# A change to a kernel

A Trainium2 kernel in Tile. Each change is traced through the code before it is run; then its result is given, and at the end why.

## The inputs

From the reference program:

~~~python
D_MODEL = 1024
BATCH = 1
SEQ = 512
DEPTH = 2
DEC_BATCH = 1
DEC_SEQ = 1024
PAST_LEN = 128
CONV_WIDTH = D_MODEL // 2
CONV_GROUPS = 8
CONV_K = 31
FOURIER_WIDTH = D_MODEL // 2
FOURIER_GROUPS = 4
FOURIER_GROUP_DIM = FOURIER_WIDTH // FOURIER_GROUPS
SHORT_WIDTH = D_MODEL
SHORT_GROUPS = 16
SHORT_K = 3
EPS = 1e-6
N_EVEN = (DEPTH + 1) // 2
N_ODD = DEPTH // 2
IN_EVEN = 2 * CONV_WIDTH + FOURIER_WIDTH + CONV_WIDTH + FOURIER_WIDTH
IN_ODD = 4 * SHORT_WIDTH
MIX_EVEN = CONV_WIDTH + FOURIER_WIDTH
kernel_name = "hybrid_conformer_fnet_shortconv_encoder"
_drawn_inputs = setup_inputs
def setup_inputs(seed: int = 0) -> dict:
    key = jax.random.key(seed)
    ks = jax.random.split(key, 20)
    f32 = jnp.float32
    nrm = lambda k, shape, scale: jax.random.normal(k, shape, f32) * scale
    return {
        "x_prompt": nrm(ks[0], (BATCH, SEQ, D_MODEL), 1.0),
        "x_sample": nrm(ks[1], (DEC_BATCH, DEC_SEQ, D_MODEL), 1.0),
        "ev_norm": 1.0 + nrm(ks[2], (N_EVEN, D_MODEL), 0.02),
        "ev_w_in": nrm(ks[3], (N_EVEN, D_MODEL, IN_EVEN), D_MODEL ** -0.5),
        "ev_conv_w": nrm(ks[4], (N_EVEN, CONV_K, CONV_WIDTH), CONV_K ** -0.5),
        "ev_conv_b": nrm(ks[5], (N_EVEN, CONV_WIDTH), 0.02),
        "ev_ln_g": 1.0 + nrm(ks[6], (N_EVEN, CONV_WIDTH), 0.02),
        "ev_ln_b": nrm(ks[7], (N_EVEN, CONV_WIDTH), 0.02),
        "ev_w_four": nrm(ks[8], (N_EVEN, FOURIER_GROUPS, FOURIER_GROUP_DIM, FOURIER_GROUP_DIM), FOURIER_GROUP_DIM ** -0.5),
        "ev_w_out": nrm(ks[9], (N_EVEN, MIX_EVEN, D_MODEL), MIX_EVEN ** -0.5),
        "od_norm": 1.0 + nrm(ks[10], (N_ODD, D_MODEL), 0.02),
        "od_w_in": nrm(ks[11], (N_ODD, D_MODEL, IN_ODD), D_MODEL ** -0.5),
        "od_conv_w": nrm(ks[12], (N_ODD, SHORT_K, SHORT_WIDTH), SHORT_K ** -0.5),
        "od_conv_b": nrm(ks[13], (N_ODD, SHORT_WIDTH), 0.02),
        "od_w_out": nrm(ks[14], (N_ODD, SHORT_WIDTH, D_MODEL), SHORT_WIDTH ** -0.5),
        "final_norm": 1.0 + nrm(ks[15], (D_MODEL,), 0.02),
    }
def setup_inputs(seed=0):
    import zlib
    import numpy as np
    out = dict(_drawn_inputs(seed))
    spreads = {}
    factors = {'ev_norm': 3.976,
     'ev_conv_b': 4.745,
     'ev_ln_g': 7.57,
     'ev_ln_b': 8.0,
     'od_norm': 3.038,
     'od_conv_b': 24.499,
     'final_norm': 8.178}
    for name, (base, spread) in spreads.items():
        noise = np.random.default_rng([zlib.crc32(name.encode()), seed]).standard_normal(out[name].shape)
        drawn = base * np.exp(spread * noise) if base else spread * noise
        out[name] = __import__('jax').numpy.asarray(drawn.astype(out[name].dtype))
    for name, factor in factors.items():
        out[name] = (out[name] * factor).astype(out[name].dtype)
    return out
~~~

## The kernel

This version passes the check below. Parts that the changes do not touch are left out, as marked.

~~~python
import math
from contextlib import ExitStack
import concourse.bass as bass
import concourse.tile as tile
from concourse import mybir
from concourse._compat import with_exitstack
F32 = mybir.dt.float32
F32R = mybir.dt.float32r
I32 = mybir.dt.int32
AF = mybir.ActivationFunctionType
ALU = mybir.AluOpType
NOSYNC = mybir.DependencyInfo(mybir.DependencyClass.NoSync, mybir.DependencyReason.DATA)
P = 128
CH = 512
HF = 256
D = 1024
KD = D // P
EPS = 1e-6
CK = 31
# ... lines 20 to 26 left out
PC_N2 = PC_N1 + 8
PC_N3 = PC_N2 + 8
PC_SW = PC_N3 + 8
PC_SB = PC_SW + 24
# ... lines 31 to 35 left out
class Seq:
    def __init__(self, tag, length, x, out):
        self.tag = tag
        self.T = length
        self.nc = length // CH
        self.x = x
        self.out = out
        self.parts = self.nc
        self.a = []
        self.az = [[None] * 4 for _ in range(self.nc)]
        self.y1 = [[None] * KD for _ in range(self.nc)]
        self.y2 = [[None] * KD for _ in range(self.nc)]
        self.x1 = [[None] * KD for _ in range(self.nc)]
        self.sm2 = [None] * self.nc
        self.r = None
@with_exitstack
def encoder(ctx: ExitStack, tc: tile.TileContext, xp, xs, w1, w1o, w2, w2o, wf4, par, cst, cdft, dft, outp, outs):
# ... lines 53 to 57 left out
    dram = ctx.enter_context(tc.tile_pool(name="dram", bufs=1, space=bass.MemoryType.DRAM))
    uid = [0]
    def nm(s):
        uid[0] += 1
        return f"{s}_{uid[0]}"
    def pg(tag, s, dt=F32):
        return pool.tile([P, CH], dt, name=nm(s), tag=tag, bufs=BUFS[tag])
    def dp(s, width):
        return pool.tile([P, width], F32, name=nm(s), tag="dp", bufs=4)
    def sm(s, width=4, dt=F32):
        return pool.tile([P, width], dt, name=nm(s), tag="sm", bufs=12)
    def ps(s):
        return psum.tile([P, CH], F32, name=nm(s), tag="mm", bufs=4)
    def ps_st(s, width=CH):
        return psum.tile([P, width], F32, name=nm(s), tag="st", bufs=2)
    S = Seq("s", 1024, xs, outs)
    Q = Seq("p", 512, xp, outp)
# ... lines 75 to 78 left out
    nyq = cpool.tile([P, 2], F32R, name="nyq")
    ident = cst_sb[:, CC_ID:CC_ID + P]
    alt = cst_sb[:, CC_ALT:CC_ALT + HF]
    def col(i):
        return par_sb[:, i:i + 1]
    def tt(out, a, b, op, eng=nc.vector):
        return eng.tensor_tensor(out=out, in0=a, in1=b, op=op)
    def split(src, tag, s, eng=nc.vector):
        hi = pg(tag, s + "h", F32R)
        lo = pg(tag, s + "l", F32R)
# ... lines 89 to 129 stand in the diff
        hh, hl, lh = (wh, 0), (wh, 1), (wl, 0)
        ks = range(KD)
        if kind == 0:
            seq = [(t, k) for t in (hh, hl, lh) for k in ks]
        elif kind == 1:
            seq = [(t, k) for k in ks for t in (hh, hl, lh)]
        else:
            seq = [(t, k) for k in ks for t in (hh, hl)] + [(lh, k) for k in ks]
        width = cols.stop - cols.start
        for n, ((a, b), k) in enumerate(seq):
# ... lines 140 to 142 left out
    def project_pair(ws, act):
        outs = [ps("pa"), ps("pb")]
        for k in range(KD):
            for out, (wh, wl) in zip(outs, ws):
                for n, (a, b) in enumerate(((wh, 0), (wh, 1), (wl, 0))):
                    nc.tensor.matmul(out, a[k], act[k][b], start=(k == 0 and n == 0), stop=(k == KD - 1 and n == 2))
        return outs
    def inv_sqrt(v, n):
# ... lines 151 to 154 left out
        nc.vector.tensor_scalar(out=yn.bitcast(I32), in0=sh, scalar1=-1.0, scalar2=float(MAGIC),
                                op0=ALU.mult, op1=ALU.add)
        for _ in range(3):
            tt(t, yn, yn, ALU.mult)
# ... lines 159 to 161 left out
    def rstd_bcast(acc, n, width=CH):
        nb = width // P
        with tc.high_priority():
# ... lines 165 to 168 left out
            nc.vector.tensor_scalar(out=v[:, 0:nb], in0=cs[:, 0:nb], scalar1=1.0 / n, scalar2=EPS,
                                    op0=ALU.mult, op1=ALU.add)
# ... lines 171 to 173 left out
            tt(yl[:, 0:nb], y[:, 0:nb], yh[:, 0:nb].bitcast(F32), ALU.subtract)
            dh, dl = pg("dg", "dh", F32R), pg("dg", "dl", F32R)
            for b in range(nb):
                sl = slice(b * P, (b + 1) * P)
                nc.vector.tensor_scalar(out=dh[:, sl], in0=ident, scalar1=yh[:, b:b + 1].bitcast(F32),
                                        scalar2=None, op0=ALU.mult)
                nc.scalar.activation(dl[:, sl], ident, AF.Copy, scale=yl[:, b:b + 1])
# ... lines 181 to 184 left out
    class SqSum:
        def __init__(self, width=CH, tag="SQ"):
            self.acc = None
            self.tag = tag
            self.w = width
        def add(self, x):
            if self.acc is None:
                self.acc = pg("acc", "acc")[:, 0:self.w]
                return nc.scalar.activation(self.acc, x, AF.Square), None
            sq = pg(self.tag, "sq")[:, 0:self.w]
            return nc.scalar.activation(sq, x, AF.Square), tt(self.acc, self.acc, sq, ALU.add)
    def norm_apply(xt, r, gcol, on_pool=(), tag="H"):
        res = []
# ... lines 198 to 204 stand in the diff
        for k in ks:
            x = pg("F", "x")
            nc.sync.dma_start(x, seq.x[k, c])
            xt.append(x)
        return xt
    def norm_in(seq, c):
        xt = load_x(seq, c)
        acc = SqSum()
        for x in xt:
            acc.add(x)
        return norm_apply(xt, rstd_bcast(acc.acc, D), PC_N1, (3, 7) if c else ())
    def norm_late(seq, xt):
        res = []
        for k in range(KD):
            hi, lo = pg("H", "rh", F32R), pg("H", "rl", F32R)
            hi_i = nc.scalar.activation(hi, xt[k], AF.Copy, scale=col(PC_N1 + k))
            lo_i = nc.vector.scalar_tensor_tensor(out=lo, in0=xt[k], scalar=col(PC_N1 + k), in1=hi.bitcast(F32),
                                                  op0=ALU.mult, op1=ALU.subtract)
            res.append((hi, lo))
        return res, hi_i, lo_i
    def norm_late_r(seq, xt, hi_i, lo_i):
        acc = SqSum()
        for x in xt:
            i, j = acc.add(x)
            order(i, hi_i)
            if j is not None:
                order(j, lo_i)
        r = rstd_bcast(acc.acc, D)
        seq.r = pg("acc", "rq")
        nc.scalar.copy(seq.r, r)
    def order(ins, before):
        tc.add_manual_dep(ins.ins, before.ins.name, NOSYNC, reason="issue order")
# ... lines 237 to 242 left out
    def l1_glu(seq, h, skew=False, w0=None):
# ... lines 244 to 284 left out
    def l1_fin(seq, h):
        seq.fold = []
        seq.mid = pool.tile([P, 8], F32, name=nm("mid"), tag="mid" + seq.tag, bufs=1)
        for g in range(4):
            w = load_w(w1, 8 + g)
            mid = seq.mid[:, 2 * g:2 * g + 2]
            if seq is S:
                pa = project("fa", w, h[0])
                lo = pg("T", "xa")
                nc.scalar.copy(lo, pa)
                pb = project("fb", w, h[1])
                e, o = pg("T", "e"), pg("T", "o")
                fold(lo[:, 1:], pb[:, CH - 1:0:-1], e[:, 1:], o[:, 1:])
                ec, es = pg("F", "ec"), pg("F", "es")
                fold(e[:, 1:HF], e[:, CH - 1:HF:-1], ec[:, 1:HF], ec[:, HF + 1:])
                fold(o[:, 1:HF], o[:, CH - 1:HF:-1], es[:, HF + 1:], es[:, 1:HF])
                tt(ec[:, 0:1], pb[:, 0:1], lo[:, 0:1], ALU.add)
                tt(ec[:, HF:HF + 1], lo[:, 0:1], pb[:, 0:1], ALU.subtract)
                nc.gpsimd.memset(es[:, 0:HF + 1:HF], 0.0)
                nc.scalar.copy(mid[:, 0:1], e[:, HF:HF + 1])
                nc.scalar.copy(mid[:, 1:2], o[:, HF:HF + 1])
                seq.fold.append((ec, es))
            else:
                pa = project("fa", w, h[0])
                lo = pg("T", "xa")
                tt(lo, pa, seq.r, ALU.mult)
                eo = pg("FQ", "eo")
                fold(lo[:, 1:HF], lo[:, CH - 1:HF:-1], eo[:, 1:HF], eo[:, HF + 1:])
                nc.scalar.copy(eo[:, 0:1], lo[:, 0:1])
                nc.gpsimd.memset(eo[:, HF:HF + 1], 0.0)
                nc.scalar.copy(mid[:, 0:1], lo[:, HF:HF + 1])
                seq.fold.append((eo[:, 0:HF], eo[:, HF:]))
    def l1_az(seq, h, c, js):
# ... lines 318 to 325 stand in the diff
            for _ in range(n):
                yield 1
            l1_az(seq, h, c, [j])
        yield 1
    def fourier_tables(seq):
        seq.tab = {}
        for part in range(seq.parts):
            for q in range(2):
                t = ld("tb", dft[2 * part + q])
                seq.tab[q, part] = split(t, "F", "tb")
        wf4_sb = ld("w4", wf4)
        base = 0 if seq is S else 2 * P
        chan_dft = ld("cd", cdft)
        seq.wcs = []
        for q in range(2):
            pw = ps_st("wcs")
            nc.tensor.matmul(pw, chan_dft[:, base + q * P:base + (q + 1) * P], wf4_sb, start=True, stop=True)
            t = pg("T", "wcs")
            nc.scalar.copy(t, pw)
            seq.wcs.append(t)
    def fourier(seq):
        np_, tab, wcs = seq.parts, seq.tab, seq.wcs
        def channels(g):
            z = []
            for q in range(2):
                pq = ps_st("z")
                src = seq.fold[g][q]
                for st in range(2 * np_):
                    sl = slice(st * P, (st + 1) * P)
                    nc.tensor.matmul(pq[:, sl], src[:, sl], wcs[q][:, g * P:(g + 1) * P], start=True, stop=True)
                hi, lo = pg("T", "zh", F32R), pg("T", "zl", F32R)
# ... lines 357 to 371 left out
        for g in range(4):
# ... lines 373 to 375 left out
            for q in range(2):
                pq = ps("pq")
                for part in range(np_):
                    n = 0
                    for st in range(2):
                        zs = slice((2 * part + st) * P, (2 * part + st + 1) * P)
                        ts = slice(st * HF, (st + 1) * HF)
# ... lines 383 to 419 left out
    def interleave(*gens):
        gens = list(gens)
        while gens:
            for g in list(gens):
                if next(g, 0) == 0:
                    gens.remove(g)
    def l1_fz(seq, h, c, gs=range(4)):
# ... lines 427 to 433 left out
    def psum_wide():
        return psum.tile([P, 2 * CH], F32, name=nm("cv"), tag="cv", bufs=1)
    def taps(acc, src, w0, b0, n, width=CK):
        nc.vector.tensor_scalar(out=acc, in0=src[:, 0:n], scalar1=col(w0), scalar2=col(b0), op0=ALU.mult, op1=ALU.add)
        for t in range(1, width):
            nc.vector.scalar_tensor_tensor(out=acc, in0=src[:, t:t + n], scalar=col(w0 + t), in1=acc,
                                           op0=ALU.mult, op1=ALU.add)
    def conv31(seq, js=range(4)):
        for j in js:
            a = seq.a[j]
            acc = psum_wide()[:, 0:seq.T]
            taps(acc, a, PC_CW + j * CK, PC_CB + j, seq.T)
            nc.scalar.copy(a[:, 0:seq.T], acc)
    def layer_norm(seq, c):
        v = [seq.a[j][:, c * CH:(c + 1) * CH] for j in range(4)]
        t = pg("lx", "ls")
        tt(t, v[0], v[1], ALU.add)
        tt(t, t, v[2], ALU.add)
        tt(t, t, v[3], ALU.add)
        with tc.high_priority():
            th, tl = split(t, "dg", "lt")
            mu = ps_st("mu")
            nc.tensor.matmul(mu, lnmean, th, start=True, stop=False)
            nc.tensor.matmul(mu, lnmean, tl, start=False, stop=True)
        acc = SqSum(tag="lx")
        for j in range(4):
            tt(v[j], v[j], mu, ALU.subtract)
            acc.add(v[j])
        r = rstd_bcast(acc.acc, 512)
        for j in range(4):
            tt(v[j], v[j], r, ALU.mult)
            nc.scalar.activation(v[j], v[j], AF.Silu, bias=col(PC_LB + j), scale=col(PC_LG + j))
# ... lines 466 to 472 stand in the diff
            act[k] = split(seq.y1[c][k], "H", "y", nc.gpsimd if seq is Q and k % 2 else nc.vector)
        acc = seq.sm2[c] = SqSum()
        for m in range(KD):
            w = load_w(w1o, m)
            xr = ld("xr", seq.x[m, c])
            pq = project("o1", w, act, int(m == 0))
            x1 = xr
            tt(x1, pq, xr, ALU.add)
            sp = dram.tile([P, CH], F32, name=nm("x1d"), tag=f"x1d{seq.tag}{c}{m}", bufs=1)
# ... lines 482 to 490 stand in the diff
        tp = pool.tile([P, T + 2], F32, name=nm("tp"), tag="ap", bufs=4)
        nc.vector.memset(tp[:, 0:1], 0.0)
        nc.vector.memset(tp[:, T + 1:T + 2], 0.0)
        wu = load_w(w2, j)
# ... lines 495 to 587 stand in the diff
                def run(x):
                    t = ld("xr", seq.x[m, c])
                    tt(t, x, t, ALU.add)
                    return t
                return run
            def after(ij):
                c, m = at[ij]
                def run(x, t=None):
                    t = t if t is not None else ld("xr", seq.x[m, c])
                    tt(t, x, t, ALU.add)
                    sp = dram.tile([P, CH], F32, name=nm("x1d"), tag=f"x1d{seq.tag}{c}{m}", bufs=1)
                    nc.sync.dma_start(sp, t)
# ... lines 600 to 609 stand in the diff
                for h in range(2):
                    x = ld("x1r", seq.x1[c][k + 4 * h])
                    nc.vector.scalar_tensor_tensor(out=x, in0=x, scalar=col(PC_N2 + k + 4 * h), in1=r[c],
# ... lines 613 to 669 stand in the diff
                seq.y2[c][j] = y
                return
            d = dram.tile([P, CH], F32, name=nm("yd"), tag=f"yd{c}{j}", bufs=1)
# ... lines 673 to 711 stand in the diff
                else:
                    t = pg("T", "x2")
                nc.sync.dma_start(t, seq.x1[c][m])
                return t
            def before(ij):
                c, m = at[ij]
                def run(x):
                    t = room(c, m)
                    tt(t, x, t, ALU.add)
                    return t
                return run
            def after(ij):
                c, m = at[ij]
                def run(x, t=None):
                    t = t if t is not None else room(c, m)
                    tt(t, x, t, ALU.add)
# ... lines 728 to 735 stand in the diff
        wd = cols.stop - cols.start
        xr = pg("lx", "xr2")[:, 0:wd]
        nc.sync.dma_start(xr, seq.x1[c][m][:, cols])
        pq = project("o2", w, act, order, cols)[:, 0:wd]
        x2 = pg(tag, "x2")[:, 0:wd]
        tt(x2, pq, xr, ALU.add)
        acc.add(x2)
        xt.append(x2)
    def finish(seq, c, acc, xt, cols, on_pool=()):
        wd = cols.stop - cols.start
        r = rstd_bcast(acc.acc, D, wd)[:, 0:wd]
        if on_pool:
            rs = pg("T", "rs")[:, 0:wd]
            nc.scalar.copy(rs, r)
        for m in range(KD):
            o = xt[m]
            if m in on_pool:
                nc.scalar.activation(o, o, AF.Copy, scale=col(PC_N3 + m))
                nc.gpsimd.tensor_tensor(out=o, in0=o, in1=rs, op=ALU.mult)
            else:
                nc.vector.scalar_tensor_tensor(out=o, in0=o, scalar=col(PC_N3 + m), in1=r,
                                               op0=ALU.mult, op1=ALU.mult)
            nc.sync.dma_start(seq.out[m, c][:, cols], o)
    def l2_out_last(seq, c, act, beside):
        half = [slice(0, HF), slice(HF, CH)]
        acc = [SqSum(HF), SqSum(HF)]
        xt = [[], []]
        w = {}
        lag = 2
        steps = []
        for m in range(KD + lag):
            if m < KD:
                steps.append((0, m))
            if m >= lag:
# ... lines 770 to 776 stand in the diff
            if (i, m) == (0, KD - 1):
                finish(seq, c, acc[0], xt[0], half[0], range(KD))
        finish(seq, c, acc[1], xt[1], half[1], (0,))
    def ld(s, src, tag="ld"):
        t = pg(tag, s)
        nc.sync.dma_start(t, src)
        return t
    nc.scalar.dma_start(par_sb, par)
    xq = load_x(Q, 0, range(0, 1))
    w0 = load_w_pair(w1, 4, 0, lambda: xq.extend(load_x(Q, 0, range(1, 4))))
    xq += load_x(Q, 0, range(4, KD))
    one = pg("T", "one")
    nc.vector.memset(one, 1.0)
    nc.vector.tensor_copy(ones_r, one[:, 0:P])
    nc.vector.tensor_scalar(out=lnmean, in0=one[:, 0:P], scalar1=1.0 / 512.0, scalar2=None, op0=ALU.mult)
    nc.scalar.dma_start(cst_sb, cst)
    hq, hi_i, lo_i = norm_late(Q, xq)
    hq = [hq]
    norm_late_r(Q, xq, hi_i, lo_i)
    l1_glu(Q, hq, False, w0)
    nc.scalar.copy(nyq, cst_sb[:, CC_ALP:CC_ALP + 2])
    fourier_tables(Q)
    l1_fin(Q, hq)
    hs = [norm_in(S, 0)]
    interleave(fourier(Q), azs(Q, hq, 0, range(4), 1))
    hs.append(norm_in(S, 1))
    l1_fz(Q, hq, 0)
    l1_glu(S, hs, True)
    fourier_tables(S)
    l1_fin(S, hs)
    conv31(Q)
    layer_norm(Q, 0)
    interleave(fourier(S), azs(S, hs, 0, range(4), 1))
    l1_fz(S, hs, 0)
    gate(Q, 0)
    l1_out(Q, 0)
# ... lines 813 to 841 stand in the diff
    import concourse.bacc as bacc
    from concourse.bass_utils import run_bass_kernel_spmd
    f32 = np.float32
    def acts(x):
        t = x.shape[1]
        return np.ascontiguousarray(x[0].T.reshape(KD, P, t // CH, CH).transpose(0, 2, 1, 3))
    def weight(w):
        m = w.shape[1] // P
        return np.ascontiguousarray(w.reshape(KD, P, m, P).transpose(2, 1, 0, 3).reshape(m, P, KD * P))
# ... lines 851 to 883 left out
    args = [nc.dram_tensor(k, a.shape, mybir.dt.from_np(a.dtype), kind="ExternalInput").ap() for k, a in arrays.items()]
    for k, c in (("yp", 1), ("ys", 2)):
        args.append(nc.dram_tensor(k, (KD, c, P, CH), F32, kind="ExternalOutput").ap())
# ... lines 887 to 894 left out
~~~

## The check

Each version is built for the chip and then run in the instruction-level simulator with its race detector on. The run must end, and the outputs must be finite and agree with the reference within bounds. A version can fail by a data race, a semaphore race, a deadlock, NaN or inf, wrong values, a read of memory that it has not written, or a refusal by the build. The simulator fills memory that was never written with NaN and refuses most reads of bytes that still belong to an earlier tile. Tile gives a tile its slot at its first write; tiles of one tag take their slots in the order in which the code first writes them, while other ready work may be reordered; a deadlock over slots is found when the kernel is built. The race detector takes semaphore waits and drains, with what follows from them, as order. Queue order serves between TensorE's matmuls and transposes, except in the row-tile case below; on another engine it does not order a compute instruction's write after an earlier compute instruction's read, whatever the distance. It also counts as data races, when nothing orders them, two engines on one PSUM bank and 32-partition quadrant, reads included; two matmuls from different row tiles of one tiling mode into one bank and quadrant; and two Pool instructions in which different Q7 cores both read or both write the same 16 partitions, the cores being counted from each operand's start partition. A wait on an engine's compute instruction covers its earlier compute instructions. Most reads of SBUF or PSUM bytes last written under another tensor's name are refused, padding included.

## Change 1, to the kernel above

~~~diff
--- before.py
+++ after.py
@@ -89,41 +89,37 @@
         nc.scalar.copy(hi, src)
         tt(lo, src, hi.bitcast(F32), ALU.subtract, eng)
         return hi, lo
-    def load_w(src, m, pieces=1, tag=None):
-        wf = pool.tile([P, KD * P], F32, name=nm("wf"), tag="wf", bufs=2)
-        n = KD * P // pieces
+    def wtile():
+        return pool.tile([P, KD * P], F32R, name=nm("wo"), tag="wo", bufs=4)
+    def wraw(src, m, h):
+        t = pool.tile([P, CH], F32, name=nm("wf"), tag="wf", bufs=4)
+        nc.sync.dma_start(t, src[m, :, h * CH:(h + 1) * CH])
+        return t
+    def wsplit(t, hi, lo, eng):
+        nc.scalar.copy(hi, t)
+        eng.tensor_tensor(out=lo, in0=t, in1=hi.bitcast(F32), op=ALU.subtract)
+    def cut(ts):
+        per = KD // len(ts)
+        return [ts[k // per][:, (k % per) * P:(k % per + 1) * P] for k in range(KD)]
+    def load_w(src, m, tag=None):
         if tag is None:
-            wh = pool.tile([P, KD * P], F32R, name=nm("wh"), tag="wh", bufs=2)
-            wl = pool.tile([P, KD * P], F32R, name=nm("wl"), tag="wl", bufs=2)
-            wh = [wh[:, i * n:(i + 1) * n] for i in range(pieces)]
-            wl = [wl[:, i * n:(i + 1) * n] for i in range(pieces)]
+            wh, wl = [[t[:, i * CH:(i + 1) * CH] for i in range(2)] for t in (wtile(), wtile())]
         else:
-            wh = [pg(tag, "wh", F32R) for _ in range(pieces)]
-            wl = [pg(tag, "wl", F32R) for _ in range(pieces)]
-        for i in range(pieces):
-            src_i = wf[:, i * n:(i + 1) * n]
-            nc.sync.dma_start(src_i, src[m, :, i * n:(i + 1) * n])
-            nc.scalar.copy(wh[i], src_i)
-            nc.gpsimd.tensor_tensor(out=wl[i], in0=src_i, in1=wh[i].bitcast(F32), op=ALU.subtract)
-        per = KD // pieces
-        def cut(t):
-            return [t[k // per][:, (k % per) * P:(k % per + 1) * P] for k in range(KD)]
+            wh, wl = [[pg(tag, "wp", F32R) for _ in range(2)] for _ in range(2)]
+        for t, hi, lo in zip([wraw(src, m, h) for h in range(2)], wh, wl):
+            wsplit(t, hi, lo, nc.gpsimd)
         return cut(wh), cut(wl)
     def load_w_pair(src, ma, mb, between):
-        wf = [pool.tile([P, KD * P], F32, name=nm("wf"), tag="wf", bufs=2) for _ in range(2)]
-        wh = [pool.tile([P, KD * P], F32R, name=nm("wh"), tag="wh", bufs=2) for _ in range(2)]
-        wl = [pool.tile([P, KD * P], F32R, name=nm("wl"), tag="wl", bufs=2) for _ in range(2)]
+        wh = [wtile() for _ in range(2)]
+        wl = [wtile() for _ in range(2)]
         for i in range(2):
             sl = slice(i * CH, (i + 1) * CH)
-            for t, m in zip(wf, (ma, mb)):
-                nc.sync.dma_start(t[:, sl], src[m, :, sl])
+            wf = [wraw(src, m, i) for m in (ma, mb)]
             for t, hi, lo, eng in zip(wf, wh, wl, (nc.gpsimd, nc.vector)):
-                nc.scalar.copy(hi[:, sl], t[:, sl])
-                eng.tensor_tensor(out=lo[:, sl], in0=t[:, sl], in1=hi[:, sl].bitcast(F32), op=ALU.subtract)
+                wsplit(t, hi[:, sl], lo[:, sl], eng)
             if i == 0:
                 between()
-        return [([h[:, k * P:(k + 1) * P] for k in range(KD)], [t[:, k * P:(k + 1) * P] for k in range(KD)])
-                for h, t in zip(wh, wl)]
+        return [(cut([h]), cut([t])) for h, t in zip(wh, wl)]
     def project(s, w, act, kind=0, cols=slice(0, CH)):
         out = ps(s)
         wh, wl = w
@@ -198,7 +194,7 @@
         for k in range(KD):
             nc.vector.scalar_tensor_tensor(out=xt[k], in0=xt[k], scalar=col(gcol + k), in1=r,
                                            op0=ALU.mult, op1=ALU.mult)
-            res.append(split(xt[k], tag, "n", nc.gpsimd if k in on_pool else nc.vector))
+            res.append(split(xt[k], tag or ("FQ", "F")[k // 4], "n", nc.gpsimd if k in on_pool else nc.vector))
         return res
     def load_x(seq, c, ks=range(KD)):
         xt = []
@@ -318,8 +314,12 @@
         for j in js:
             w = load_w(w1, 12 + j)
             pq = project("az", w, h[c])
-            t = pg("F" if seq is S else "FQ", "az")
+            t = pg("T" if seq is S else "FQ", "az")
             act_scaled(seq, t, pq, AF.Silu)
+            if seq is S:
+                d = dram.tile([P, CH], F32, name=nm("azd"), tag=f"az{c}{j}", bufs=1)
+                nc.sync.dma_start(d, t)
+                t = d
             seq.az[c][j] = t
     def azs(seq, h, c, js, n):
         for j in js:
@@ -466,7 +466,8 @@
             seq.y1[c][j] = v[j]
     def gate(seq, c):
         for j in range(4):
-            tt(seq.y1[c][j], seq.y1[c][j], seq.az[c][j], ALU.mult, nc.gpsimd if c == 1 and j % 2 else nc.vector)
+            az = ld("az", seq.az[c][j]) if seq is S else seq.az[c][j]
+            tt(seq.y1[c][j], seq.y1[c][j], az, ALU.mult, nc.gpsimd if c == 1 and j % 2 else nc.vector)
     def l1_out(seq, c):
         act = [None] * KD
         for k in (4, 5, 6, 7, 0, 1, 2, 3):
@@ -482,9 +483,9 @@
             nc.sync.dma_start(sp, x1)
             seq.x1[c][m] = sp
             acc.add(x1)
-    def norm_mid(seq, c, tag):
+    def norm_mid(seq, c):
         r = rstd_bcast(seq.sm2[c].acc, D)
-        return norm_apply([ld("x1r", seq.x1[c][k]) for k in range(KD)], r, PC_N2, (), tag)
+        return norm_apply([ld("x1r", seq.x1[c][k]) for k in range(KD)], r, PC_N2, (), None)
     def l2_in(seq, h, j):
         T = seq.T
         w0 = PC_SW + 3 * j
@@ -495,93 +496,136 @@
         wc = load_w(w2, 16 + j)
         u = pg("T", "u")
         nc.scalar.copy(u, project("u", wu, h))
+        yield 1
         tt(tp[:, 1:1 + T], project("c", wc, h), u, ALU.mult)
         v = pool.tile([P, T], F32, name=nm("v"), tag="ap", bufs=4)
         taps(v, tp, w0, PC_SB + j, T, 3)
+        yield 1
         wz = load_w(w2, 24 + j)
         t = pg("T", "z")
         nc.scalar.activation(t, project("z", wz, h), AF.Silu)
         tt(v, v, t, ALU.mult)
+        yield 1
         wb = load_w(w2, 8 + j)
         y = pg("lx", "y2")
         tt(y, project("b", wb, h), v, ALU.mult)
         d = dram.tile([P, CH], F32, name=nm("yd"), tag=f"ydq{j}", bufs=1)
         nc.sync.dma_start(d, y)
         seq.y2[0][j] = d
-    HOME = {1: "H", 2: "H", 6: "H", 7: "H", 5: "FQ", 3: "F", 4: "F"}
-    turn = [0]
-    def halves(src, ma, mb, flip=False):
-        w = []
-        for m in (ma, mb):
-            wf = pool.tile([P, KD * P], F32, name=nm("wf"), tag="wf", bufs=2)
-            for h in (1, 0) if flip else (0, 1):
-                t = wf[:, h * CH:(h + 1) * CH]
-                nc.sync.dma_start(t, src[m, :, h * CH:(h + 1) * CH])
-                w.append(t)
-        a11, a12, a21, a22 = w
-        s1, s2, s3, s4 = [pg("T", "as") for _ in range(4)]
-        sums = {6: ((s1, a21, a22, ALU.add), (s2, s1, a11, ALU.subtract)), 7: ((s3, a11, a21, ALU.subtract),),
-                3: ((s4, a12, s2, ALU.subtract),)}
-        res = {}
-        for p, t in ((1, a11), (2, a12), (6, s2), (5, s1), (7, s3), (3, s4), (4, a22)):
-            for o, x, y, op in sums.get(p, ()):
-                tt(o, x, y, op)
-            turn[0] += 1
-            hl = pool.tile([P, KD * P], F32R, name=nm("wo"), tag=("wh", "wl")[turn[0] % 2], bufs=2)
+        yield 1
+    HOME = {1: "H", 5: "H", 2: "H", 6: "H", 7: "FQ", 4: "F", 3: "F"}
+    ORDER = (1, 5, 2, 6, 7, 4, 3)
+    class Pair:
+        def __init__(self, ops, src, ma, mb, before, after, flip=False):
+            self.ops, self.src, self.m, self.h = ops, src, (ma, mb), (1, 0) if flip else (0, 1)
+            self.before, self.after = before, after
+            self.w = {}
+            self.t = {}
+            self.raw = self.left = None
+        def load(self):
+            if self.raw is None:
+                self.raw = [wraw(self.src, self.m[r], self.h[c]) for r, c in ((0, 0), (1, 0), (1, 1), (0, 1))]
+        def sums(self):
+            if self.left is None:
+                a11, a21, a22, a12 = self.raw
+                s1, s2, s3, s4 = [pg("T", "as") for _ in range(4)]
+                tt(s1, a21, a22, ALU.add)
+                tt(s2, s1, a11, ALU.subtract)
+                tt(s3, a11, a21, ALU.subtract)
+                tt(s4, a12, s2, ALU.subtract)
+                self.left = {1: a11, 5: s1, 2: a12, 6: s2, 7: s3, 4: a22, 3: s4}
+        def weight(self, p):
+            self.load()
+            t = self.raw[0]
+            if p != 1:
+                self.sums()
+                t = self.left[p]
+            hl = wtile()
             hi, lo = hl[:, 0:CH], hl[:, CH:]
-            nc.scalar.copy(hi, t)
-            tt(lo, t, hi.bitcast(F32), ALU.subtract, nc.gpsimd)
-            res[p] = (hi, lo)
-        return res
-    def strassen(ops, w, before, after):
-        def product(p, out, first=False):
+            wsplit(t, hi, lo, nc.gpsimd)
+            self.w[p] = (hi, lo)
+        def product(self, p, out, first=False):
             n = 0
-            for pairs in (((0, 0), (0, 1)), ((1, 0),)):
+            for some in (((0, 0), (0, 1)), ((1, 0),)):
                 for k in range(KD // 2):
-                    for a, b in pairs:
-                        nc.tensor.matmul(out, w[p][a][:, k * P:(k + 1) * P], ops[p][k][b],
+                    for a, b in some:
+                        nc.tensor.matmul(out, self.w[p][a][:, k * P:(k + 1) * P], self.ops[p][k][b],
                                          start=(first and n == 0), stop=(n == 11), skip_group_check=True)
                         n += 1
-        x, y, z = ps("X"), ps("Y"), ps("Z")
-        product(1, x, True)
-        t11 = before[11](x)
-        product(2, y, True)
-        after[11](y, t11)
-        product(6, x)
-        t12 = before[12](x)
-        product(5, z, True)
-        t22 = before[22](z)
-        product(7, x)
-        after[22](x, t22)
-        product(3, z)
-        after[12](z, t12)
-        product(4, x)
-        after[21](x)
-    def out_ops_early(seq, ops):
-        for i in range(4):
-            b11, b12, b21 = seq.y1[0][4 + i], seq.y1[1][4 + i], seq.y1[0][i]
-            t1 = pg("T", "bs")
+        def go(self, p):
+            t, before, after = self.t, self.before, self.after
+            if p == 1:
+                self.x = ps("X")
+                self.product(1, self.x, True)
+                t[11] = before[11](self.x)
+            elif p == 5:
+                self.z = ps("Z")
+                self.product(5, self.z, True)
+                t[22] = before[22](self.z)
+            elif p == 2:
+                y = ps("Y")
+                self.product(2, y, True)
+                after[11](y, t[11])
+            elif p == 6:
+                self.product(6, self.x)
+                t[12] = before[12](self.x)
+            elif p == 7:
+                self.product(7, self.x)
+                after[22](self.x, t[22])
+            elif p == 4:
+                self.product(4, self.x)
+                after[21](self.x)
+            else:
+                self.product(3, self.z)
+                after[12](self.z, t[12])
+    def steps(jobs):
+        return [(j, p) for j in jobs for p in ORDER]
+    def run(seq, late, look=3):
+        for i in range(-look, len(seq)):
+            if 0 <= i + look < len(seq):
+                j, p = seq[i + look]
+                j.weight(p)
+            if 0 <= i + look + 2 < len(seq):
+                seq[i + look + 2][0].load()
+            if i >= 0:
+                late.get(i, lambda: None)()
+                j, p = seq[i]
+                j.go(p)
+    def four():
+        return [pool.tile([P, CH], F32, name=nm("bs"), tag="ap", bufs=4) for _ in range(4)]
+    def keep_op(ops, p, t, s, eng=nc.vector):
+        ops[p].append(split(t, HOME[p], s, eng))
+    def out_ops(seq, ops):
+        quad = [(seq.y1[0][4 + i], seq.y1[1][4 + i], seq.y1[0][i], seq.y1[1][i]) for i in range(4)]
+        for i, (b11, b12, b21, b22) in enumerate(quad):
+            t1, t2 = [pg("T", "bs") for _ in range(2)]
             tt(t1, b12, b11, ALU.subtract)
-            ops[1].append(split(b11, "H", "ys"))
-            ops[5].append(split(t1, "FQ", "ys"))
-            ops[2].append(split(b21, "H", "ys", nc.gpsimd if i % 2 else nc.vector))
-    def out_ops_late(seq, ops):
-        for i in range(4):
-            b11, b12, b21, b22 = seq.y1[0][4 + i], seq.y1[1][4 + i], seq.y1[0][i], seq.y1[1][i]
-            t1, t2, t3, t4 = [pg("T", "bs") for _ in range(4)]
+            keep_op(ops, 1, b11, "ys")
+            keep_op(ops, 5, t1, "ys", nc.gpsimd if i % 2 else nc.vector)
+            yield 1
+            keep_op(ops, 2, b21, "ys")
+            tt(t2, b22, t1, ALU.subtract)
+            keep_op(ops, 6, t2, "ys", nc.gpsimd if i % 2 else nc.vector)
+            yield 1
+        yield 0
+        for b11, b12, b21, b22 in quad:
+            t3 = pg("T", "bs")
+            tt(t3, b22, b12, ALU.subtract)
+            keep_op(ops, 7, t3, "ys")
+        yield 1
+        for b11, b12, b21, b22 in quad:
+            t1, t2, t4 = four()[:3]
             tt(t1, b12, b11, ALU.subtract)
             tt(t2, b22, t1, ALU.subtract)
-            ops[6].append(split(t2, "H", "ys"))
-            tt(t3, b22, b12, ALU.subtract)
-            ops[7].append(split(t3, "H", "ys", nc.gpsimd if i % 2 else nc.vector))
             tt(t4, b21, t2, ALU.subtract)
-            ops[4].append(split(t4, "F", "ys"))
-        for i in range(4):
-            ops[3].append(split(seq.y1[1][i], "F", "ys", nc.gpsimd if i % 2 else nc.vector))
+            keep_op(ops, 4, t4, "ys")
+        yield 1
+        for i, (_, _, _, b22) in enumerate(quad):
+            keep_op(ops, 3, b22, "ys", nc.gpsimd if i % 2 else nc.vector)
+        yield 1
     def l1_out_two(seq, ops):
         acc = seq.sm2 = [SqSum(), SqSum()]
-        for ma in range(0, KD, 2):
-            w = halves(w1o, ma, ma + 1, True)
+        def job(ma):
             at = {11: (0, ma), 12: (1, ma), 21: (0, ma + 1), 22: (1, ma + 1)}
             def before(ij):
                 c, m = at[ij]
@@ -600,10 +644,10 @@
                     seq.x1[c][m] = sp
                     acc[c].add(t)
                 return run
-            strassen(ops, w, {ij: before(ij) for ij in (11, 12, 22)}, {ij: after(ij) for ij in at})
-    def l2_ops(seq, ops):
+            return Pair(ops, w1o, ma, ma + 1, {ij: before(ij) for ij in (11, 12, 22)}, {ij: after(ij) for ij in at}, True)
+        return [job(ma) for ma in range(0, KD, 2)]
+    def l2_ops(seq, ops, far):
         r = [rstd_bcast(seq.sm2[c].acc, D) for c in range(2)]
-        far = {3: [], 4: []}
         for k in range(KD // 2):
             b = {}
             for c in range(2):
@@ -613,57 +657,67 @@
                                                    op0=ALU.mult, op1=ALU.mult)
                     b[h, c] = x
             b11, b12, b21, b22 = b[0, 0], b[0, 1], b[1, 0], b[1, 1]
-            ops[1].append(split(b11, "H", "b"))
-            ops[2].append(split(b21, "H", "b"))
             t1, t2, t3, t4 = [pg("T", "bs") for _ in range(4)]
+            keep_op(ops, 1, b11, "b")
             tt(t1, b12, b11, ALU.subtract)
+            keep_op(ops, 5, t1, "bs")
+            keep_op(ops, 2, b21, "b")
+            yield 1
             tt(t2, b22, t1, ALU.subtract)
             tt(t3, b22, b12, ALU.subtract)
             tt(t4, b21, t2, ALU.subtract)
-            for p, t in ((3, b22), (4, t4)):
+            for p, t in ((3, b22), (7, t3), (4, t4)):
                 d = dram.tile([P, CH], F32, name=nm("bd"), tag=f"bd{p}{k}", bufs=1)
                 nc.sync.dma_start(d, t)
                 far[p].append(d)
-            for p, t in ((6, t2), (5, t1), (7, t3)):
-                ops[p].append(split(t, HOME[p], "bs", nc.gpsimd if p == 7 else nc.vector))
-        return far
+            keep_op(ops, 6, t2, "bs")
+            yield 1
     def prep_far(ops, far):
-        for p in (3, 4):
-            for d in far[p]:
-                ops[p].append(split(ld("bf", d), "F", "bf"))
-    def taken(x):
-        t = pg("T", "mc")
-        nc.scalar.copy(t, x)
-        return t
-    def l2_in_two(seq, ops, j):
+        ts = [ld("bf", d) for d in far[7]]
+        yield 1
+        for p, after in ((7, 4), (4, 3), (3, None)):
+            for n, t in enumerate(ts):
+                keep_op(ops, p, t, "bf", nc.gpsimd if n % 2 else nc.vector)
+            ts = [ld("bf", d) for d in far.get(after, ())]
+            yield 1
+    def taken(tag):
+        def run(x):
+            t = pool.tile([P, CH], F32, name=nm("mc"), tag=tag, bufs=4) if tag == "ap" else pg(tag, "mc")
+            nc.scalar.copy(t, x)
+            return t
+        return run
+    TAKEN = {11: taken("T"), 12: taken("ap"), 22: taken("ap")}
+    def l2_two(seq, ops, j):
         T = seq.T
         w0 = PC_SW + 3 * j
-        tp = dp("tp", T + 2)
-        nc.vector.memset(tp[:, 0:1], 0.0)
-        nc.vector.memset(tp[:, T + 1:T + 2], 0.0)
         u = {}
-        def keep(c):
-            def run(x, t):
-                tt(t, x, t, ALU.add)
-                u[c] = t
-            return run
-        def c0(x):
-            tt(tp[:, 1:1 + CH], x, u[0], ALU.mult)
+        lo, hi = slice(0, CH), slice(CH, 2 * CH)
+        def keep(x, t):
+            tt(t, x, t, ALU.add)
+            u[0] = t
         def c1(x, t):
             tt(t, x, t, ALU.add)
             u["c1"] = t
-        strassen(ops, halves(w2, j, 16 + j), {11: taken, 12: taken, 22: taken},
-                 {11: keep(0), 22: c1, 12: keep(1), 21: c0})
-        tt(tp[:, 1 + CH:1 + T], u[1], u["c1"], ALU.mult)
-        v = psum_wide()
-        taps(v, tp, w0, PC_SB + j, T, 3)
-        z = {}
+        def c0(x):
+            tp = u["tp"] = dp("tp", T + 2)
+            nc.vector.memset(tp[:, 0:1], 0.0)
+            nc.vector.memset(tp[:, T + 1:T + 2], 0.0)
+            tt(tp[:, 1:1 + CH], x, u[0], ALU.mult)
+        def u1(x, t):
+            tp = u["tp"]
+            tt(t, x, t, ALU.add)
+            tt(tp[:, 1 + CH:1 + T], t, u["c1"], ALU.mult)
+            u["v"] = psum_wide()
+            taps(u["v"], tp, w0, PC_SB + j, T, 3)
         def zed(c):
             def run(x, t):
                 tt(t, x, t, ALU.add)
                 nc.scalar.activation(t, t, AF.Silu)
-                tt(t, v[:, c * CH:(c + 1) * CH], t, ALU.mult)
-                z[c] = t
+                tt(t, u["v"][:, (lo, hi)[c]], t, ALU.mult)
+                u["z", c] = t
+                if c == 1:
+                    tt(u["b1"], u["b1"], t, ALU.mult)
+                    put(1, u["b1"])
             return run
         def put(c, y):
             if j == KD - 1:
@@ -673,39 +727,45 @@
             nc.sync.dma_start(d, y)
             seq.y2[c][j] = d
         def b0(x):
-            tt(z[0], x, z[0], ALU.mult)
-            put(0, z[0])
+            tt(u["z", 0], x, u["z", 0], ALU.mult)
+            put(0, u["z", 0])
         def b1(x, t):
             tt(t, x, t, ALU.add)
-            z["b1"] = t
-        strassen(ops, halves(w2, 24 + j, 8 + j), {11: taken, 12: taken, 22: taken},
-                 {11: zed(0), 22: b1, 12: zed(1), 21: b0})
-        tt(z["b1"], z["b1"], z[1], ALU.mult)
-        put(1, z["b1"])
-    def l2_out_ops(seq):
-        ops = {p: [] for p in range(1, 8)}
+            u["b1"] = t
+        return [Pair(ops, w2, j, 16 + j, TAKEN, {11: keep, 22: c1, 21: c0, 12: u1}),
+                Pair(ops, w2, 24 + j, 8 + j, TAKEN, {11: zed(0), 22: b1, 21: b0, 12: zed(1)})]
+    def l2_out_ops(seq, ops):
         def y2(c, k):
             return ld("y2", seq.y2[c][k]) if k < KD - 1 else seq.y2[c][k]
         for i in range(KD // 2):
+            b11, b12 = y2(0, i), y2(1, i)
+            t1 = pg("T", "bs")
+            tt(t1, b12, b11, ALU.subtract)
+            keep_op(ops, 1, b11, "ys")
+            keep_op(ops, 5, t1, "ys")
+        yield 1
+        for i in range(KD // 2):
             b11, b12, b21, b22 = y2(0, i), y2(1, i), y2(0, i + 4), y2(1, i + 4)
-            t1, t2, t3, t4 = [pg("T", "bs") for _ in range(4)]
+            t1, t2, t3, t4 = four()
+            keep_op(ops, 2, b21, "ys")
             tt(t1, b12, b11, ALU.subtract)
             tt(t2, b22, t1, ALU.subtract)
             tt(t3, b22, b12, ALU.subtract)
             tt(t4, b21, t2, ALU.subtract)
-            for p, t in ((1, b11), (2, b21), (6, t2), (5, t1), (7, t3), (3, b22), (4, t4)):
-                ops[p].append(split(t, HOME[p], "ys", nc.gpsimd if p in (7, 3) else nc.vector))
-        return ops
+            for p, t in ((6, t2), (7, t3), (4, t4), (3, b22)):
+                keep_op(ops, p, t, "ys", nc.gpsimd if p in (7, 3) else nc.vector)
+        yield 1
     def l2_out_two(seq, ops):
         acc = [SqSum(), SqSum()]
         xt = [[None] * KD, [None] * KD]
-        for ma in range(0, KD, 2):
-            w = halves(w2o, ma, ma + 1)
+        def job(ma):
             at = {11: (0, ma), 12: (1, ma), 21: (0, ma + 1), 22: (1, ma + 1)}
             if ma < 4:
-                both = {m: dp("x2", 2 * CH) for m in (ma, ma + 1)}
-            def room(c, m, both=both, ma=ma):
+                both = {}
+            def room(c, m):
                 if ma < 4:
+                    if m not in both:
+                        both[m] = dp("x2", 2 * CH)
                     t = both[m][:, c * CH:(c + 1) * CH]
                 elif ma == 4:
                     t = pool.tile([P, CH], F32, name=nm("x2"), tag="ap", bufs=4)
@@ -728,8 +788,8 @@
                     xt[c][m] = t
                     acc[c].add(t)
                 return run
-            strassen(ops, w, {ij: before(ij) for ij in (11, 12, 22)}, {ij: after(ij) for ij in at})
-        return lambda: [finish(seq, c, acc[c], xt[c], slice(0, CH)) for c in range(2)]
+            return Pair(ops, w2o, ma, ma + 1, {ij: before(ij) for ij in (11, 12, 22)}, {ij: after(ij) for ij in at})
+        return [job(ma) for ma in range(0, KD, 2)], lambda: [finish(seq, c, acc[c], xt[c], slice(0, CH)) for c in range(2)]
     def y2_split(seq, c, tag):
         return [split(ld("y2", seq.y2[c][k]), tag, "ys") for k in range(KD)]
     def l2_out_tile(seq, c, m, w, act, acc, xt, tag, order, cols):
@@ -770,7 +830,7 @@
                 steps.append((1, m - lag))
         for i, m in steps:
             if i == 0:
-                w[m] = load_w(w2o, m, 2, "H")
+                w[m] = load_w(w2o, m, "H")
             l2_out_tile(seq, c, m, w[m], act, acc[i], xt[i], ("F", "FQ")[i], int(m == 0), half[i])
             if (i, m) == (0, 0):
                 beside()
@@ -813,29 +873,41 @@
     l1_fz(S, hs, 1)
     l1_az(S, hs, 1, range(4))
     conv31(S)
-    hm = norm_mid(Q, 0, "H")
+    hm = norm_mid(Q, 0)
+    def spaced(gen, n):
+        while True:
+            for _ in range(n - 1):
+                yield 1
+            if next(gen, 0) == 0:
+                return
+            yield 1
+    def some_l2_in(h, js):
+        for j in js:
+            yield from l2_in(Q, h, j)
+    def two_norms():
+        for c in range(2):
+            layer_norm(S, c)
+            yield 1
+        for c in range(2):
+            gate(S, c)
+            yield 1
+        while next(late):
+            yield 1
     yo = {p: [] for p in range(1, 8)}
-    for j in range(5):
-        l2_in(Q, hm, j)
-        if j < 2:
-            layer_norm(S, j)
-        elif j == 2:
-            gate(S, 0)
-            gate(S, 1)
-            out_ops_early(S, yo)
-    out_ops_late(S, yo)
-    l1_out_two(S, yo)
-    hm = norm_mid(Q, 0, "F")
-    l2_in(Q, hm, 5)
+    late = out_ops(S, yo)
+    interleave(some_l2_in(hm, range(5)), spaced(two_norms(), 2))
+    def on(gen, start=0):
+        return {start + n: lambda: next(gen, None) for n in range(8)}
+    hm2 = []
+    seq = steps(l1_out_two(S, yo))
+    run(seq, {**on(late, 1), len(seq) - 2: lambda: hm2.extend(norm_mid(Q, 0))})
     ops = {p: [] for p in range(1, 8)}
-    far = l2_ops(S, ops)
-    l2_in(Q, hm, 6)
-    l2_in(Q, hm, 7)
-    prep_far(ops, far)
-    for j in range(8):
-        l2_in_two(S, ops, j)
-    ops = l2_out_ops(S)
-    fin_s = l2_out_two(S, ops)
+    far = {3: [], 7: [], 4: []}
+    interleave(some_l2_in(hm2, range(5, 8)), l2_ops(S, ops, far))
+    zo = {p: [] for p in range(1, 8)}
+    jobs_out, fin_s = l2_out_two(S, zo)
+    two = steps([x for j in range(KD) for x in l2_two(S, ops, j)])
+    run(two + steps(jobs_out), {**on(prep_far(ops, far)), **on(l2_out_ops(S, zo), len(two))})
     l2_out_last(Q, 0, y2_split(Q, 0, "H"), fin_s)
 def kernel(**inputs):
     import numpy as np
~~~

### Trace

1. Hunks in order.
   - Weight loaders: tags "wh" and "wl" become one tag "wo" ([P,1024], bufs=4). "wf" becomes [P,512], bufs=4.
   - `norm_apply`: a None tag sends k 0..3 to "FQ" and 4..7 to "F".
   - `l1_az`: S spills az from a "T" tile to DRAM `az{c}{j}`.
   - `gate`: loads that spill through "ld".
   - `norm_mid`: loses its tag argument. `l2_in`: becomes a generator.
   - `halves`/`strassen`: become `Pair`, `steps`, `run`, with product order 1,5,2,6,7,4,3 and a changed HOME.
   - `out_ops`, `l2_ops`, `prep_far`, `l2_out_ops`: become generators. `far` gains product 7.
   - `l2_two`: uses "T"/"ap" copies, with `tp` from "dp". `l2_out_two`: lazy `both`.
   - Driver: interleaves the generators.

2. Space. "wh" and "wl" were 2×4 KiB each, 16 KiB together; "wo" is 4×4 KiB, 16 KiB. "wf" was 2×4 KiB and is now 4×2 KiB. No pool grows. The BUFS table is left out and unedited.

3. Do the four "wo" slots cover the lookahead? Trips i=-3,-2,-1 write weights 0,1,2. Trip 0 writes weight 3, then product 0 runs. Trip 1 writes weight 4 into the slot of weight 0, whose last reader, `j.go` at trip 0, is already in the code. At most i..i+3 are live, exactly four. `load_w` takes two tiles and `load_w_pair` four, the same two weights as before. Closed.

4. "wf": can `load` of the next pair need a slot whose reader comes later? The next pair loads when i+5 is its position 0, so the weight just made at i+3 is position 5, p=4, which reads `a22`. `a12` was read at position 2 and by the sums; `a11` and `a21` by position 1. All four raw tiles have had their last reader issued. On the first trip `weight(1)` itself loads. No cycle.

5. Is the Strassen algebra preserved? `raw` is built as (0,0),(1,0),(1,1),(0,1) and unpacked as `a11, a21, a22, a12`, which agrees. s1=a21+a22, s2=s1-a11, s3=a11-a21, s4=a12-s2 match the removed block. X holds P1, then P1+P6 (copied as t12), then +P7 (22 with t22=P5), then +P4 (21). Z holds P5, then +P3 (12 with t12). These are the old sums.

6. Accumulation bits: only products 1, 2 and 5 start with `first=True`, each on its own "mm" tile. The Trainium skill's PSUM page says a start clears bits over a whole bank in the written quadrants, and that engine reads leave the bits alone. Two live tiles never share a bank, so product 5's start cannot disturb X. X, Z and Y are live together, with a fourth "mm" slot for the next X; the old X and Z release after products 4 and 3. The mid-group reads of x by `before` become tracked dependencies against the next product.

7. Are the operands written before each product? `late = out_ops`: `two_norms` drains eight ones and stops at `yield 0`, so products 1, 5, 2 and 6 are complete. `on(late, 1)` gives product 7 at trip 1, 4 at trip 2, 3 at trip 3; they are used at positions 4, 5, 6. `prep_far`: trip 0 loads 7, trip 1 splits 7, trip 2 splits 4, trip 3 splits 3. `l2_out_ops` at len(two)=112 fills 1 and 5, at 113 the rest; `late` is called before `go`. The key ranges 0..7 and 112..119 do not overlap. Each lambda closes over its own call's `gen`.

8. `l2_two` values: `keep` at p2 sets u[0]; `c1` at p7; `c0` at p4 makes `tp`; `u1` at p3 reads tp and c1, then fills `v`. In the second pair z0 comes at p2, b1 at p7, `b0` reads z0 at p4, and `zed(1)` at p3 reads b1 and v. Each name exists before its read. `tp` columns 0 and T+1 are memset and 1..T are written in two halves. `v` is one wide PSUM tile; the next `u1` follows the last `zed(1)`.

9. PSUM operands: `tt(t, u["v"][...], t)` has one PSUM input, `c0` and `b0` one (x), and `u1` multiplies two SBUF tiles. The limit of one PSUM tensor input holds; Pool only gets SBUF tiles.

10. Tag "ap", bufs=4, is the tight one. At j=7 `put(1, u["b1"])` keeps an "ap" tile as y2[1][7], read only at i=3 of `l2_out_ops`. `four()` then asks for four more each trip. Deadlock? First writes are t1, t2, t3, t4. t1's last reader is the write of t2, so when t4 is written the live set is t2, t3, t4 and y2[1][7]: four. t2, t3 and t4 release after their splits, ahead of the next trip. It fits exactly. The ma=4 `room` tiles come later. In `out_ops`, three "ap" tiles run after `l2_in` has finished with its own.

11. "H" takes products 1, 5, 2, 6: 4×4×2=32 tiles, as 1, 2, 6, 7 did. "FQ" takes 8 and "F" 16, as before. hm occupies 8 "FQ" and 8 "F", and is released by `l2_in` j=4 before product 7's operands are written.

12. The second `norm_mid` runs at trip 26, ahead of the last products 4 and 3, whose operands fill "F". Its k=4..7 splits may wait for product 4. Does product 4 wait on them? It needs x after `after[22]`, its weight, and ops[4], all issued earlier; its own "ld" comes only in `after[21]`. That "ld" queues behind eight x1r loads, which drain as FQ splits and then F splits run. t12 stays in "ld" until product 3, which needs no "ld". No cycle.

13. "T": s1..s4 plus u[0] make five at trip position 5; at 112, s3, s4, y2[0][7] and t1. Fourier already holds two `wcs` plus two hi/lo pairs, so there is room. The S az tile is transient: ACT writes it, one DMA reads it. `gate` reads the DRAM tile after its tracked write. Lines 427-433, which may touch other az tiles, are left out; the printed `l1_az` and `gate` agree.

14. "dp": `both[m]` appears at first use, two tiles per job for ma 0 and 2, four in all, after the last `tp`. The st tiles r[0], r[1] fill bufs=2 during `l2_ops`, but the interleaved `l2_in` uses only "mm".

15. Weighing: no fault has been met. The riskiest access is `four()` beside the kept y2[1][7]; it is closed by `tt(t2, b22, t1, ALU.subtract)`, which frees t1 before t4 is written. The remaining doubt is a slot deadlock through the unprinted BUFS. A pass is forecast.

Verdict before the run: it passes the check (chance of passing: 81 in 100).

### Result

The version passed the check.

## Why change 1 passed

A near version deadlocked:

~~~text
DeadlockException: Deadlock detected!
Tile xr_999_5163 (needed by I-5164, InstDMACopy from kernel.py::825) is waiting for a slot of tag 'ld' of pool 'pool' (bufs=4); all of that tag's slots are held by xr_936_4971, xr_939_4990, xr_942_5009, xr_945_5028.
Tile wf_922_4929 (needed by I-4930, InstDMACopy from kernel.py::96) is waiting for a slot of tag 'wf' of pool 'pool' (bufs=4); all of that tag's slots are held by wf_917_4918, wf_918_4920, wf_920_4925, wf_921_4927.
Tile tp_1534_7791 (needed by I-7792, InstMemset from kernel.py::688) is waiting for a slot of tag 'dp' of pool 'pool' (bufs=4); all of that tag's slots are held by tp_1350_6651, tp_1396_6936, tp_1442_7221, tp_1488_7506.
[cut]
~~~

From that version to this one (the hunks that bear on the fault; 9 others are left out):

~~~diff
--- before.py
+++ after.py
@@ -574,9 +579,6 @@
                 self.product(3, self.z)
                 after[12](self.z, t[12])
-    def steps(jobs, lead=0):
-        if not lead:
-            return [(j, p) for j in jobs for p in ORDER]
-        a, b = [[(j, p) for p in ORDER] for j in jobs[:2]]
-        return a[:lead] + b[:lead] + a[lead:] + b[lead:] + steps(jobs[2:])
+    def steps(jobs):
+        return [(j, p) for j in jobs for p in ORDER]
     def run(seq, late, look=3):
         for i in range(-look, len(seq)):
@@ -875,20 +892,21 @@
             gate(S, c)
             yield 1
-        yield from out_ops_early(S, yo)
+        while next(late):
+            yield 1
     yo = {p: [] for p in range(1, 8)}
+    late = out_ops(S, yo)
     interleave(some_l2_in(hm, range(5)), spaced(two_norms(), 2))
-    def drain(gen):
-        return lambda: [None for _ in gen]
-    run(steps(l1_out_two(S, yo), 2), {4: drain(out_ops_late(S, yo))})
-    hm = norm_mid(Q, 0, "F")
+    def on(gen, start=0):
+        return {start + n: lambda: next(gen, None) for n in range(8)}
+    hm2 = []
+    seq = steps(l1_out_two(S, yo))
+    run(seq, {**on(late, 1), len(seq) - 2: lambda: hm2.extend(norm_mid(Q, 0))})
     ops = {p: [] for p in range(1, 8)}
-    far = {3: [], 4: []}
-    interleave(some_l2_in(hm, range(5, 8)), spaced(l2_ops(S, ops, far), 2))
+    far = {3: [], 7: [], 4: []}
+    interleave(some_l2_in(hm2, range(5, 8)), l2_ops(S, ops, far))
     zo = {p: [] for p in range(1, 8)}
     jobs_out, fin_s = l2_out_two(S, zo)
     two = steps([x for j in range(KD) for x in l2_two(S, ops, j)])
-    out_ops = l2_out_ops(S, zo)
-    run(two + steps(jobs_out, 2), {5: drain(prep_far(ops, far)), len(two): lambda: next(out_ops),
-                                   len(two) + 4: drain(out_ops)})
+    run(two + steps(jobs_out), {**on(prep_far(ops, far)), **on(l2_out_ops(S, zo), len(two))})
     l2_out_last(Q, 0, y2_split(Q, 0, "H"), fin_s)
 def kernel(**inputs):
~~~

The tightest place is the shared "wf" and "wo" rings. `steps` returns `[(j, p) for j in jobs for p in ORDER]`, so when a pair's four raw halves are requested, the previous pair has already issued `weight(4)`, the last read of a raw tile. Every "wf" slot then frees without any later instruction.

The near version returned `a[:lead] + b[:lead] + a[lead:] + b[lead:]` with lead 2. In its first trip, `weight(1)` loads a (wf_915 to wf_918, then one "wo" name), and the lookahead loads b from wf_920. The message fits: wf_917 and wf_918 are a's `a22` and `a12`, wf_920 and wf_921 b's `a11` and `a21`, and wf_922 is b's `a22`.

`s1 = a21 + a22` for b's product 5 needs wf_922. The two slots that a still holds are freed only by a's `weight(2)` and `weight(4)`, whose "wo" tiles come after b's product 5 in the tag's first-write order. That closes a cycle. The "wo" link is read from the code, as the message is cut.

The "ld" tiles xr_936 to xr_945, three names apart, fit `before` of trips 0 to 3, and "dp" is likely backed up behind them. The deciding rule, that tiles of one tag are first written in code order, comes from the check; bufs=4 from the code.

On a chip. No chip run of this version is shown, and a pass in the simulator leaves that open.

The trace in hindsight. Step 4 decided it: at the next pair's load "the weight just made at i+3 is position 5, p=4, which reads `a22`". Step 3 supplies the "wo" half of the argument.

Step 2 is false: "No pool grows". The DRAM pool gains eight `az{c}{j}` tiles and four `bd7{k}` tiles; SBUF stays at 16 KiB for "wo" and 8 KiB for "wf".

Step 13's "so there is room" and step 14's "r[0], r[1] fill bufs=2" rest partly on left-out lines. Step 15 ranked `four()` as riskiest, while the near run failed at the place that step 4 closes. The pass settles the "T", "H", "FQ" and "F" counts for the build.

To carry over. When a lookahead loop reorders work from two jobs over small shared tags, find each raw tile's last reader and check that it does not sit behind, in another tag's first-write order, a tile that needs the slot.
